# A change to a kernel

A Trainium2 kernel in raw Bass. Each change is traced through the code before it is run; then its result is given, and at the end why.

## The inputs

From the reference program:

~~~python
D_MODEL = 1024
BATCH = 1
SEQ = 512
DEPTH = 1
CHUNK = 64
Q_BLOCK = 128
N_MEM = 256
HEAD_DIM = 64
A_HEADS = 4
A_QK_DIM = HEAD_DIM
A_V_DIM = 2 * HEAD_DIM
B_HEADS = 8
B_DIM = HEAD_DIM
B_LEFT_CHUNKS = 8
B_BAND = B_LEFT_CHUNKS + 1
REL_CLIP = 128
C_HEADS = 4
C_DIM = 128
D_FF = 2816
ROPE_THETA = 10000.0
EPS = 1e-6
NEG = -1e30
N_BRANCH = 3
A_Q = A_HEADS * 2 * A_QK_DIM
A_V = A_HEADS * A_V_DIM
B_W = B_HEADS * B_DIM
C_W = C_HEADS * C_DIM
BRANCH_W = 512
IN_COLS = 2 * A_Q + A_V + 3 * B_W + C_W
_first_inputs = first_inputs
_narrow_inputs = first_inputs
MEM_LEN = 256
NSA_HEADS = 16
NSA_KV_GROUPS = 4
NSA_HPG = NSA_HEADS // NSA_KV_GROUPS
CMP_LEN = 32
CMP_STRIDE = 16
CMP_HIDDEN = 256
SEL_BLOCK = 64
SEL_TOPK = 8
WINDOW = 512
ROPE_THETA_2 = 500000.0
ROPE_DIM = HEAD_DIM // 4
RNN_WIDTH = D_MODEL
RNN_BLOCKS = 16
RNN_BLOCK_DIM = RNN_WIDTH // RNN_BLOCKS
CONV_WIDTH = 4
RGLRU_C = 8.0
XATTN_HEADS = 4
XATTN_WIDTH = XATTN_HEADS * HEAD_DIM
D_FF_2 = 4 * D_MODEL
def setup_inputs(seed=0):
    out = dict(first_inputs(seed))
    for name, value in second_inputs(seed + 1).items():
        if name != "x":
            out[name + "_2"] = value
    return out
def setup_inputs(seed=0):
    import zlib
    import numpy as np
    out = dict(_drawn_inputs(seed))
    spreads = {}
    factors = {'mem_2': 8.0,
     'g_mix_2': 8.0,
     'w_in_2': 8.0,
     'cmp_pos_k_2': 8.0,
     'cmp_pos_v_2': 64.0,
     'w_cmp_k1_2': 8.0,
     'w_cmp_k2_2': 8.0,
     'w_cmp_v1_2': 8.0,
     'w_cmp_v2_2': 8.0,
     'conv_w_2': 64.0,
     'conv_b_2': 64.0,
     'w_rg_a_2': 64.0,
     'b_rg_a_2': 64.0,
     'w_rg_i_2': 64.0,
     'b_rg_i_2': 64.0,
     'rg_lambda_2': 64.0,
     'g_mem_2': 8.0,
     'w_mem_kv_2': 8.0,
     'w_xo_2': 8.0,
     'w_o_2': 8.0,
     'g_mlp_2': 64.0,
     'g_final_2': 8.062,
     'w_up_2': 6.456,
     'w_down_2': 5.896}
    for name, (base, spread) in spreads.items():
        noise = np.random.default_rng([zlib.crc32(name.encode()), seed]).standard_normal(out[name].shape)
        drawn = base * np.exp(spread * noise) if base else spread * noise
        out[name] = __import__('jax').numpy.asarray(drawn.astype(out[name].dtype))
    for name, factor in factors.items():
        out[name] = (out[name] * factor).astype(out[name].dtype)
    return out
~~~

## The kernel

This version passes the check below. Parts that the changes do not touch are left out, as marked.

~~~python
import math
from contextlib import ExitStack
import numpy as np
import concourse.bass as bass
from concourse import mybir
F32 = mybir.dt.float32
F32R = mybir.dt.float32r
ACT = mybir.ActivationFunctionType
ALU = mybir.AluOpType
AX = mybir.AxisListType
P = 128
T = 512
# ... lines 13 to 15 left out
MEM = 256
# ... lines 17 to 22 left out
NCMP = 31
NC32 = 32
HD = 64
LAMBDA_INIT = 0.8 - 0.6 * math.exp(-0.3 * 0)
VEC_COLS = {}
# ... lines 28 to 52 left out
        at, n = CST_COLS[name]
# ... lines 54 to 81 left out
def build(nc, a, out):
    ctx = ExitStack()
    with ctx:
        sem = lambda name: ctx.enter_context(nc.semaphore(name))
        BASE, TAIL, END = 16512, 224640, 229344
        top = [BASE]
        peak = [0]
        def place(name, shape, dt=F32, at=None):
            size = 4
            for n in shape[1:]:
                size *= n
            off = top[0] if at is None else at
            t = nc.alloc_sbuf_tensor_at(name, shape, dt, offset=off)
            if at is None:
                top[0] += (size + 31) // 32 * 32
                peak[0] = max(peak[0], top[0])
                assert top[0] <= END, (name, top[0])
            return t
        cst = place("cst", [P, NCST])
        ones = place("ones", [P, P])
        top[0] = (top[0] + 2047) // 2048 * 2048
        xT_at = top[0]
# ... lines 104 to 109 left out
        mk_at = top[0]
        mkT = place("mkT", [P, 4, MEM])
        mv = place("mv", [P, MT, 512])
        m2kT = place("m2kT", [P, 2, MEM])
        m2v = place("m2v", [P, MT, 256])
        norm_at = top[0]
# ... lines 116 to 119 left out
        arena = top[0]
        assert arena % 2048 == 0
        top[0] = TAIL
# ... lines 123 to 129 left out
        kcT = place("kcT", [P, 2, NC32])
        vcp = place("vcp", [P, 4, HD])
        END = TAIL
        top[0] = arena
# ... lines 134 to 136 left out
        bias = place("bias", [P, T], at=S_at + 8192)
# ... lines 138 to 141 left out
        def V(name, c=0, n=1):
            at, _ = VEC_COLS[name]
            return vec[:, at + c:at + c + n]
# ... lines 145 to 148 left out
        mH = [place(f"mH{m}", [P, DC, MEM], F32R) for m in range(2)]
        mL = [place(f"mL{m}", [P, DC, MEM], F32R) for m in range(2)]
        tkM = place("tkM", [P, MT, 512])
        xin = place("xin", [P, TT, D], at=top[0])
        assert top[0] + 16384 <= END
        top[0] = arena
        gH = place("gH", [P, 16, T], F32R)
        gL = place("gL", [P, 16, T], F32R)
        act_t = [place(f"act_t{s}", [P, T]) for s in range(2)]
        prod = [place(f"prod{s}", [P, T]) for s in range(2)]
        acc_g = place("acc_g", [P, T])
# ... lines 160 to 167 stand in the diff
        PTr = place("PTr", [P, 4, 2, T], at=PT_at)
# ... lines 169 to 175 stand in the diff
        yL = place("yL", [P, DC, T], F32R, at=top[0] + 16384)
        yH = place("yH", [P, DC, T], F32R, at=arena)
        oH, oL = [], []
        for s in range(2):
# ... lines 180 to 184 left out
        top[0] = arena
# ... lines 186 to 190 left out
        w2c = place("w2c", [P, 2, 2, HD])
        kct = place("kct", [NCMP, 4, HD])
        crn = place("crn", [NCMP, 4, 4, 8])
        top[0] = arena
# ... lines 195 to 198 left out
        wrg = [place(f"wrg{s}", [P, DC, P]) for s in range(2)]
        xp = [place(f"xp{s}", [P, T + 4], at=norm_at + 2080 * s) for s in range(2)]
        rt2 = [place(f"rt2{s}", [P, T], at=norm_at + 4160 + 2048 * s) for s in range(2)]
        sp8 = place("sp8", [P, 8, 8], at=norm_at + 8256)
# ... lines 203 to 221 stand in the diff
        oxH = place("oxH", [P, 2, T], F32R)
        oxL = place("oxL", [P, 2, T], F32R)
        yx = place("yx", [P, DC, T])
        y2H = place("y2H", [P, DC, T], F32R, at=arena + 40960)
        y2L = place("y2L", [P, DC, T], F32R, at=arena + 57344)
        assert top[0] <= arena + 16384 + 8192 + 16384 + 8192
        ps = [ctx.enter_context(nc.psum_tensor(f"ps{b}", [P, T], F32)) for b in range(8)]
# ... lines 229 to 238 left out
        sq_ready, sq_used = sem("sq_ready"), sem("sq_used")
# ... lines 240 to 243 left out
        turn_full, turn_free = sem("turn_full"), sem("turn_free")
# ... lines 245 to 250 left out
        def stage(name, its, src, shp, banks, rel):
# ... lines 252 to 256 left out
            if rel[0] is None:
                count["s0"] += its
        def tok_stage(name, its, w, c0, step=512):
            src = [lambda i, h=h: rows(w)[:, 4 * h:4 * h + 4, bass.ds(i * step + c0, 512)] for h in range(2)]
            n_banks = MT if name in ("mk", "mv", "m2") else TT
            stage(name, its, src, [(4, 512)] * 2, range(n_banks), [None, n_banks - 1])
        def quad_stage(name, its, w, c0, step=512, off=256):
            stage(name, its, [cols_of(w, c0, step), cols_of(w, c0 + off, step)], [(8, 256)] * 2, range(4), [1, 3])
# ... lines 265 to 267 left out
        def ffn_stages(n, wg, wu, wd):
            for half, (c0, its, nk) in enumerate(((0, 6, 12), (1536, 5, 10))):
                stage(f"up{n}{half}", its, [cols_of(wg, c0, 256), cols_of(wu, c0, 256)], [(8, 256)] * 2, range(4), [1, 3])
# ... lines 271 to 276 left out
        for n, name in enumerate(("aq", "ak", "av", "bq", "bk", "bv", "cq")):
# ... lines 278 to 291 left out
        stage("qx", 1, [cols_of(W2, 4656, 0), cols_of(W2, 2560, 0, 48)], [(8, 256), (8, 48)], range(4), [1, 2])
# ... lines 293 to 296 left out
        for half in range(2):
# ... lines 298 to 316 left out
        G0, at = {}, 0
# ... lines 318 to 320 left out
        PREP, ta, ca = {}, 0, 0
        for n, tiles, chunks in (("mk", MT, 4), ("m2", 0, 2), ("aq", 4, 4), ("ak", 4, 4), ("oa", 0, 4), ("bq", 4, 4),
                                 ("bk", 4, 4), ("cq", 4, 4), ("q0", 4, 4), ("q1", 4, 4), ("kk", 4, 4)):
            PREP[n] = (ta, ca)
            ta, ca = ta + tiles, ca + chunks
        PREP_N = {n: j for j, n in enumerate(("mk", "aq", "ak", "bq", "bk", "cq"))}
        red0, at = {}, 0
        for n, c in (("mk", MT), ("aq", 4), ("ak", 4), ("bq", 4), ("bk", 4), ("cq", 4)):
# ... lines 329 to 345 left out
        out_ready, acc_zero, qz_zero, vc_done, wrg_zero = (sem(x) for x in ("out_ready", "acc_zero", "qz_zero", "vc_done", "wrg_zero"))
        attn_at = {}
        atc = [0, 0, 0, 0]
        for n, its, steps, turns, maps, groups in (("A", 2, 16, 8, 2, 2), ("B", 4, 8, 8, 4, 1), ("C", 2, 8, 8, 2, 2),
# ... lines 350 to 358 left out
        def load_tile(sp, S, i, s):
            nk, nc_ = S["shp"][s]
            dst = wraw[s][:, 0:nk * nc_].rearrange("p (c n) -> p c n", c=nk)
            sp.dma_start(dst, S["src"][s](i)).then_inc(w_raw[s], 16)
        block = ctx.enter_context(nc.Block())
        @block.sync
        def _(sp):
# ... lines 366 to 384 left out
        def pool_squares(pool, j, first=False):
# ... lines 386 to 388 left out
            with pool.Fori(0, DC // 2) as i:
                for s in range(2):
                    pool.wait_ge(sq_ready, i * 2 + (8 * j + s + 1))
                    pool.wait_ge(sq_used, i * 2 + (8 * j + s + 2))
                    pool.tensor_tensor(acc[:, :], acc[:, :], sqb[s][:, :], ALU.add).then_inc(sq_used, 1)
        @block.gpsimd
        def _(pool):
            pool.memset(ones[:, :], 1.0).then_inc(pool_cst, 1)
            pool.memset(eps[:, :], EPS).then_inc(pool_cst, 1)
            pool.memset(kcT[:, :, :], 0.0).then_inc(pool_cst, 1)
            pool.memset(vcp[:, :, :], 0.0).then_inc(pool_cst, 1)
# ... lines 400 to 405 stand in the diff
                    if h < 6:
                        pool.wait_ge(o_free, O_RING + attn_at["B"]["O0"])
                    else:
                        pool.wait_ge(s_masked, attn_at["B"]["S0"] + 8 * ((h - 4) // 2))
# ... lines 410 to 420 left out
            with pool.Fori(0, DC) as i:
                for s, a_ in enumerate((acc, acc_g)):
                    pool.wait_ge(sq_ready, i * 2 + (8 * NORM["final"] + s + 1))
                    pool.wait_ge(sq_used, i * 2 + (8 * NORM["final"] + s + 2))
                    pool.tensor_tensor(a_[:, :], a_[:, :], sqb[s][:, :], ALU.add).then_inc(sq_used, 1)
# ... lines 426 to 438 left out
                pool.memset(wrg[m][:, :, :], 0.0).then_inc(wrg_zero, 1)
            pool.wait_ge(wrg_zero, 2)
            for m, n in enumerate("ai"):
                w = a[f"w_rg_{n}_2"][0].rearrange("(c b) i j -> b i c j", b=2)
# ... lines 443 to 451 stand in the diff
            pool.dma_start(xT[:, :, :].rearrange("p c t -> p (c t)"), spill).then_inc(spill_back, 16)
            pool_squares(pool, NORM["g_mlp"])
            pool_squares(pool, NORM["g_final"])
        class Order:
            def __init__(self, eng, sem_):
                self.eng, self.sem, self.n, self.i, self.per = eng, sem_, 0, None, 0
            def __call__(self, ins):
                ins.then_inc(self.sem, 1)
                self.n += 1
                self.eng.wait_ge(self.sem, self.n if self.i is None else self.i * self.per + self.n)
# ... lines 462 to 480 left out
        def act_split(act, S, s, i):
# ... lines 482 to 484 left out
            if S["rel"][s] is None:
# ... lines 486 to 488 left out
            act.activation(whi[s][:, :], wraw[s][:, :], ACT.Copy).then_inc(w_hi[s], 1)
# ... lines 490 to 496 left out
        def step_of(kind, t):
            if kind == "A":
# ... lines 499 to 507 left out
        def width(kind, m, qt):
            if m == "c":
                return 4 * NC32
            return MEM if kind in ("C", "X") else P * (qt + 1)
        def turned(kind, t):
            return kind != "A" or t % 2 == 1
        def turn_no(kind, t):
            return t // 2 if kind == "A" else t
        def last_of_map(kind, t):
            if kind == "A":
# ... lines 518 to 521 left out
        class Step:
            def __init__(self, name, i, t, k):
                A = attn_at[name]
# ... lines 525 to 528 left out
                self.s = i * A["n"] + A["S0"] + t
# ... lines 530 to 533 left out
                self.u = i * A["turns"] + A["T0"] + turn_no(kind, t)
                self.tbank = ps[self.u % 2]
                ends = [x for x in range(t, A["n"]) if last_of_map(kind, x) is not None]
# ... lines 537 to 557 left out
        def pe_attention(pe, names, q_of, k_of, v_of):
            seq, lag = steps(names)
            last = len(seq) - 1
            for slot in range(len(seq) + lag):
                if slot <= last:
                    e = seq[slot]
                    if e.s >= S_RING:
                        pe.wait_ge(s_masked, e.s + 1 - S_RING)
                    if e.m == "c":
                        for q in range(TT):
                            mm = pe.matmul(e.bank[:, q * NC32:(q + 1) * NC32], q_of(e, q), k_of(e, NC32), start=True, stop=True)
                    else:
                        mm = pe.matmul(e.bank[:, 0:e.n], q_of(e, e.qt), k_of(e, e.n), start=True, stop=True)
                    mm.then_inc(s_full, 1)
                t = slot - lag
                if t >= 0 and seq[t].turned:
                    e = seq[t]
                    pe.wait_ge(s_norm, e.s + 1)
                    pe.wait_ge(t_free, e.u + 1)
                    if e.m == "c":
                        for q in range(TT):
                            mm = pe.transpose(e.tbank[0:NC32, q * P:(q + 1) * P], e.Sm[:, q * NC32:(q + 1) * NC32], ident)
                    else:
                        for kc in range(e.n // P):
                            mm = pe.transpose(e.tbank[:, kc * P:(kc + 1) * P], e.Sm[:, kc * P:(kc + 1) * P], ident)
                    mm.then_inc(t_full, 1)
                for te in ((t - 2, t - 1, t) if t == last else (t - 2,)):
                    if te < 0 or not seq[te].ends_map:
                        continue
                    e = seq[te]
                    pe.wait_ge(t_free, e.u + T_RING + 1)
                    if e.starts_group:
                        pe.wait_ge(o_free, e.G + 1)
                    v_of(e, e.pt(), e.obank).then_inc(pv_done, 1)
        def act_attention(act, names, o_to):
            seq, lag = steps(names)
            last = len(seq) - 1
            for slot in range(len(seq) + lag - 1):
                if slot <= last:
# ... lines 597 to 600 left out
                    else:
# ... lines 602 to 604 left out
                        act.activation(e.Sm[:, 0:e.n], e.Sm[:, 0:e.n], ACT.Exp, bias=st[:, 8 + e.c:9 + e.c],
                                       scale=-1.0, accum_out=st[:, 12 + e.c:13 + e.c]).then_inc(s_exp, 1)
                t = slot - (lag - 1)
                if t >= 0 and seq[t].turned:
                    e = seq[t]
                    dst = e.pt()
# ... lines 611 to 613 left out
                    if e.m == "c":
                        src, dst = e.tbank[0:NC32, :], dst[e.h % 2][0:NC32, :]
                    elif paired(e.kind):
                        src, dst = e.tbank[:, 0:e.n], dst[e.h % 2][:, 0:e.n]
                    else:
                        src = e.tbank[:, 0:e.n].rearrange("p (c q) -> p c q", c=nk)
                        dst = dst[:, 0:nk, e.qt * P:(e.qt + 1) * P]
                    act.activation(dst, src, ACT.Copy).then_inc(t_free, 1)
                for te in ((t - 4, t - 3, t - 2, t - 1, t) if t == last else (t - 4,)):
# ... lines 623 to 634 left out
                    act.activation(o_to(e), e.obank[:, :], ACT.Copy).then_inc(o_free, 1)
        def dve_attention(dve, order, names, mask_of, gate_of=None):
            seq, lag = steps(names)
            last = len(seq) - 1
            for slot in range(len(seq) + 1):
                if slot <= last:
# ... lines 641 to 643 left out
                    if e.m == "c":
# ... lines 645 to 647 left out
                        dve.tensor_tensor(v, v, st[:, 32:36].unsqueeze(2).broadcast_to([P, TT, NC32]), ALU.subtract).then_inc(s_masked, 1)
# ... lines 649 to 660 left out
                if slot:
# ... lines 662 to 664 left out
                    if e.m == "c":
# ... lines 666 to 669 left out
                        dve.tensor_tensor(v, v, st[:, 44:48].unsqueeze(2).broadcast_to([P, TT, NC32]), ALU.mult).then_inc(s_norm, 1)
# ... lines 671 to 686 left out
        def attention_over(eng, name):
            A = attn_at[name]
            eng.wait_ge(t_free, T_RING + A["T0"] + A["its"] * A["turns"])
            eng.wait_ge(o_free, O_RING + A["O0"] + A["its"] * A["groups"])
# ... lines 691 to 761 left out
        def pe_sums(pe, name):
            j = NORM[name]
            pe.wait_ge(sq_used, 2 + 8 * (j + 1))
# ... lines 765 to 771 left out
        def pe_sums_pair(pe):
            j = NORM["g_mix"]
            pe.wait_ge(sq_used, 2 + 8 * (j + 1))
            for m, a_ in enumerate((acc, acc_g)):
                pe_stat(pe, j, a_, 4 + 3 * m)
        def pe_turn(pe, name, cols, nchunks, tiles=TT, src=None):
            t0, c0 = PREP[name]
# ... lines 779 to 784 left out
            for c in range(nchunks):
                if c0 + c >= 4:
                    pe.wait_ge(turn_free, c0 + c - 3)
                for t in range(tiles):
                    mm = pe.transpose(ps[4 + (c0 + c) % 4][:, t * P:(t + 1) * P], cols(t, c), ident)
                mm.then_inc(turn_full, 1)
        def turns_over(name):
            nc.tensor.wait_ge(turn_free, PREP[name][1] + 4)
# ... lines 793 to 818 left out
        def pv_a(e, src, ob):
# ... lines 820 to 825 left out
        def pv_pair(ob, qt, nk, val, src, start=True, stop=True):
            for kc in range(nk):
                for h in range(2):
                    mm = nc.tensor.matmul(ob[HD * h:HD * h + HD, qt * P:(qt + 1) * P], val(h, kc), src[h][:, kc * P:(kc + 1) * P],
                                          start=start and kc == 0, stop=stop and kc == nk - 1)
            return mm
        def pv_b(e, src, ob):
            return pv_pair(ob, e.map, e.map + 1, lambda h, kc: Vt[:, kc, e.i * P + HD * h:e.i * P + HD * h + HD], src)
# ... lines 834 to 838 left out
        def pv_nx(e, src, ob):
            if e.kind == "X":
                return pv_pair(ob, e.map, MT, lambda h, kc: m2v[:, kc, (2 * e.i + h) * HD:(2 * e.i + h + 1) * HD], src)
            g, x = 2 * int(e.name[1]) + e.map // 9, e.map % 9
            if x == 0:
                for h in range(2):
                    mm = nc.tensor.matmul(ob[HD * h:HD * h + HD, :], vcp[:, g, :], src[h][:, :], start=True, stop=False)
                return mm
# ... lines 847 to 854 stand in the diff
            pe.wait_ge(cmp_in, 64)
            for m in range(2):
                for hc in range(2):
                    for k in range(16):
# ... lines 859 to 864 left out
                for g in range(4):
                    for hc in range(2):
                        mm = pe.matmul(ps[6 + m][0:NCMP, g * HD:(g + 1) * HD], hid[:, hc, g * NCMP:(g + 1) * NCMP],
# ... lines 868 to 870 left out
            for aa in range(2):
                mm = pe.transpose(ps[6][:, 256 + aa * NC32:256 + aa * NC32 + NCMP],
                                  kct[:, 2 * aa:2 * aa + 2, :].rearrange("p g d -> p (g d)"), ident[0:NCMP, 0:NCMP])
# ... lines 874 to 883 left out
        def _(pe):
# ... lines 885 to 913 left out
            pe.wait_ge(turn_free, 6)
# ... lines 915 to 917 left out
                    between={("chunk", 2): lambda: pe_sums(pe, "mix")})
            pe_spread(pe, NORM["mix"] + 1, 5)
            pe_toks(pe, stages["ak"], 0, hH, hL, no_wait)
            pe_turn(pe, "aq", tk_cols, 4)
# ... lines 922 to 929 stand in the diff
            pe_toks(pe, stages["bk"], 0, hH, hL, no_wait)
            pe_turn(pe, "bq", tk_cols, 4)
# ... lines 932 to 938 stand in the diff
            turns_over("cq")
            pe_attention(pe, ["C"], lambda e, q: QT[:, e.i * 2 + e.h, toks(q)], lambda e, n: mkT[:, e.i * 2 + e.h, 0:n], pv_c)
            attention_over(pe, "C")
            for n in range(3):
# ... lines 943 to 968 left out
            S = stages["qx"]
# ... lines 970 to 982 left out
            pe_turn(pe, "kk", k2_cols, 4)
            pe.wait_ge(mm_free[2], free_after(S, 2, 0))
            pe.wait_ge(mm_free[3], free_before(S, 3, 0))
            for t in range(TT):
# ... lines 987 to 1001 stand in the diff
            S = stages["xo"]
            for s in range(2):
                pe.wait_ge(w_lo[s], S["k0"] + 1)
                for g in range(4):
# ... lines 1006 to 1028 left out
        def act_norm_scale(act, name):
            j = NORM[name]
            act.wait_ge(stat_full, j + 1)
            act.activation(st[:, 0:4], ps[4][:, 0:4], ACT.Sqrt, bias=eps[:, 0:1], scale=1.0 / D).then_inc(sd_ready, 1)
        def act_hset(act, name, src_ready, src):
            j = HSET[name]
            for c in range(DC):
                src_ready(c)
                act.activation(hH[:, c, :], src(c), ACT.Copy).then_inc(h_hi, 1)
# ... lines 1038 to 1041 left out
        def gain_of(name, c):
            if isinstance(c, int):
                return V(GAIN[name], c)
            return vec[:, bass.ds(c + VEC_COLS[GAIN[name]][0], 1)]
        def act_hi(act, name, c):
            act.activation(hH[:, c, :], xT[:, c, :], ACT.Copy, scale=gain_of(name, c)).then_inc(h_hi, 1)
        def act_sq(act, j, c, i=0):
            act.wait_ge(sq_used, i * 2 + (8 * j + c + 1))
            act.activation(sqb[c % 2][:, :], xT[:, i * 2 + c, :], ACT.Square).then_inc(sq_ready, 1)
        def act_ffn_up(act, n, half):
            S = stages[f"up{n}{half}"]
            g0 = G0[f"{n}{half}"]
            def body(i):
# ... lines 1055 to 1063 left out
                for g in range(2):
                    act.wait_ge(mm_free[2 + g], free_after(S, 2 + g, i))
                    act.activation(gH[:, i * 2 + g, :], prod[g][:, :], ACT.Copy).then_inc(g_hi, 1)
                act_split(act, S, 1, i)
            loop(act, S["its"], body)
        def act_down(act, key, j=None, nxt=None):
            pair = j == NORM["final"]
            S = stages[key]
            def body(i):
                for s in range(2):
                    act_split(act, S, s, i)
                    if j is not None:
                        act.wait_ge(mm_free[2 * s], free_after(S, 2 * s, i))
                        if pair:
                            for m in range(2):
                                act.wait_ge(sq_used, i * 4 + (8 * j + 2 * s + m + 1))
                                gain = {"scale": vec[:, bass.ds(i * 2 + (VEC_COLS["final_norm"][0] + s), 1)]} if m else {}
# ... lines 1081 to 1083 left out
                    if nxt is not None:
# ... lines 1085 to 1090 left out
        def act_quad(act, name, evac, after=None):
# ... lines 1092 to 1101 left out
        def act_tok_norm(act, name, tiles, heads, tkb):
            S = stages[name]
            t0, _ = PREP[name]
            r0 = red0[name]
            act.wait_ge(sq_used, 2 + 8 * (1 if name == "mk" else NORM["mix"] + 1))
            if name == "aq":
                act.wait_ge(diag_ready, NORM["mix"] + 1)
            for t in range(tiles):
                r = {} if name == "mk" else {"scale": st[:, 4 + t:5 + t]}
# ... lines 1111 to 1114 left out
                act.activation(tkb[:, t, :], ps[t][:, :], ACT.Copy, **r).then_inc(mm_free[t], 1)
            if name != "cq":
                act_split(act, S, 1, 0)
            for t in range(tiles):
                act.wait_ge(tok_red, r0 + t + 1)
                act.activation(nst[:, 1, t, 0:heads], nst[:, 0, t, 0:heads],
                               ACT.Sqrt, bias=eps[:, 0:1], scale=heads / 512.0).then_inc(tok_sd, 1)
            if name == "cq":
                act_split(act, S, 1, 0)
        def act_turned(act, name, n, dst, scale=1.0, w=T):
            _, c0 = PREP[name]
# ... lines 1126 to 1131 stand in the diff
                r = {} if r_at is None else {"scale": st[:, r_at + t:r_at + t + 1]}
                act.wait_ge(mm_full[t], full(S, t, i))
                act.activation(dst(t), src(t), ACT.Copy, **r).then_inc(mm_free[t], 1)
            act_split(act, S, 1, i)
        @block.scalar
        def _(act):
            act.wait_ge(pool_cst, 4)
            order = Order(act, act_step)
            for m in range(2):
# ... lines 1141 to 1143 left out
                act.activation(st[:, 68 + 2 * m:70 + 2 * m], st[:, 64 + 2 * m:66 + 2 * m], ACT.Sqrt, bias=eps[:, 0:1], scale=1.0 / D).then_inc(mem_sd, 1)
# ... lines 1145 to 1148 left out
            for s in range(2):
                act.wait_ge(w_raw[s], 16)
                act.activation(whi[s][:, :], wraw[s][:, :], ACT.Copy).then_inc(w_hi[s], 1)
            for m in range(2):
                for c in range(DC):
                    n = 4 * m + c // 2
                    act.wait_ge(mem_turned, n + 1)
                    act.activation(mH[m][:, c, :], ps[n % 4][:, (c % 2) * MEM:(c % 2 + 1) * MEM], ACT.Copy,
                                   scale=V("mem_norm" if m == 0 else "g_mem", c)).then_inc(mem_hi, 1)
# ... lines 1158 to 1161 left out
            act_turned(act, "mk", 4, lambda c: mkT[:, c, :], V("c_k"), MEM)
            act_split(act, stages["m2"], 0, 0)
            S = stages["m2"]
            for t in range(MT):
                act.wait_ge(mm_full[t], full(S, t, 0))
                act.activation(m2v[:, t, :], ps[t][:, 256:512], ACT.Copy)
                act.activation(tkM[:, t, 0:256], ps[t][:, 0:256], ACT.Copy).then_inc(mm_free[t], 1)
            act_split(act, S, 1, 0)
            act_turned(act, "m2", 2, lambda c: m2kT[:, c, :], 1.0, MEM)
# ... lines 1171 to 1176 left out
            act_norm_scale(act, "mix")
            for n, name in enumerate(("aq", "ak")):
                act_split(act, stages[name], 0, 0)
                if n:
                    act_turned(act, "aq", 4, lambda c: QT[:, c, :])
# ... lines 1182 to 1188 stand in the diff
            for n, name in enumerate(("bq", "bk")):
                act_split(act, stages[name], 0, 0)
                if n:
                    act_turned(act, "bq", 4, lambda c: QT[:, c, :], gs[:, 1:2])
                act_tok_norm(act, name, TT, 8, tk)
                if n == 0:
# ... lines 1195 to 1201 stand in the diff
            act_turned(act, "cq", 4, lambda c: QT[:, c, :], gs[:, 2:3])
            act_attention(act, ["C"], lambda e: oT[:, e.i * 2 + 8 + e.g, :])
            def split_o(n):
                if n == 2:
                    act.wait_ge(mm_full[3], full(stages["gate0"], 3, 3))
                for c in range(4):
                    act.activation(oH[n % 2][:, c, :], oT[:, 4 * n + c, :], ACT.Copy).then_inc(o_hi, 1)
            act.wait_ge(o_free, O_RING + attn_at["C"]["O0"] + 4)
            act.wait_ge(turn_free, PREP["cq"][1] + 4)
            split_o(0)
            split_o(1)
            for n in range(3):
                S = stages[f"gate{n}"]
                def body(i, S=S, n=n):
                    for g in range(2):
                        act.wait_ge(mm_free[g], free_after(S, g, i))
                        act.activation(sg[g][:, :], sg[g][:, :], ACT.Sigmoid,
                                       bias=vec[:, bass.ds(i * 2 + (VEC_COLS["b_gate"][0] + 8 * n + g), 1)]).then_inc(gate_done, 1)
                    act_split(act, S, 0, i)
                    act_split(act, S, 1, i)
                    if n == 2:
                        for g in range(2):
                            act.wait_ge(y_done, i * 2 + (g + 1))
                            act.activation(yH[:, i * 2 + g, :], y[:, i * 2 + g, :], ACT.Copy).then_inc(h_hi, 1)
# ... lines 1226 to 1228 left out
            def resid_evac(name, j, nxt):
                S = stages[name]
                def evac(i, b):
                    act.wait_ge(mm_free[b], free_after(S, b, i))
                    act.wait_ge(sq_used, 8 * j + 4 * i + b + 1)
# ... lines 1234 to 1243 left out
            act.activation(st[:, 56:60], st[:, 60:64], ACT.Sqrt, bias=eps[:, 0:1], scale=1.0 / D).then_inc(sd_ready, 1)
# ... lines 1245 to 1249 left out
            for m in range(2):
# ... lines 1251 to 1256 left out
                dst = kct[:, :, :] if m == 0 else vcp[0:NCMP, :, :]
                act.activation(dst, ps[6 + m][0:NCMP, 0:256].rearrange("p (g d) -> p g d", g=4), ACT.Copy).then_inc(cmp_copied, 1)
            act.wait_ge(cmp_turn, 1)
            act.activation(kcT[:, :, 0:NCMP], ps[6][:, 256:256 + 2 * NC32].rearrange("p (a n) -> p a n", a=2)[:, :, 0:NCMP], ACT.Copy)
            act.wait_ge(cmp_copied, 2)
            act.activation(lamw[:, 6:7], lamw[:, 4:5], ACT.Copy).then_inc(vc_done, 1)
            act_quad(act, "xr", lambda i, b: None)
            act.wait_ge(sp_in, 1)
            act.activation(sp8[:, 1, :], sp8[:, 0, :], ACT.Exp, scale=-1.0).then_inc(sp_exp, 1)
            for c in range(DC):
                for m, (t, n) in enumerate(((rg, "b_rg_a"), (gi, "b_rg_i"))):
                    act.wait_ge(rg_full, 2 * c + m + 1)
                    act.activation(t[:, c, :], ps[4 + 2 * (c % 2) + m][:, :], ACT.Sigmoid, bias=V(n, c)).then_inc(rg_sig, 1)
            act.wait_ge(sp_ready, 1)
            act.wait_ge(rg_sig, 16)
            for c in range(DC):
                act.activation(av[:, c, :], rg[:, c, :], ACT.Exp, scale=sp8[:, 6, c:c + 1]).then_inc(rg_a, 1)
                act.wait_ge(rg_a, c + 1)
                act.activation(rg[:, c, :], rg[:, c, :], ACT.Tanh, scale=sp8[:, 7, c:c + 1]).then_inc(rg_t, 1)
# ... lines 1276 to 1286 left out
            for n in range(2):
                act_split(act, stages["q"], 0, n)
                if n:
                    act_turned(act, "q0", 4, lambda c: q2[:, c, :], 0.125)
                act_plain_toks(act, "q", n, lambda t: tk2[:, t, :].rearrange("p (j g d) -> p g j d", g=2, j=4),
                               src=lambda t: ps[t][:, :].rearrange("p (g j d) -> p g j d", g=2, j=4), r_at=76)
            for n, name in enumerate(("ksv", "kwv")):
                S = stages[name]
                act_split(act, S, 0, 0)
                if n == 0:
                    act_turned(act, "q1", 4, lambda c: q2[:, 4 + c, :], 0.125)
                for t in range(TT):
                    act.wait_ge(mm_full[t], full(S, t, 0))
                    r = st[:, 76 + t:77 + t]
                    act.activation(tk2[:, t, 256 * n:256 * n + 256], ps[t][:, 0:256], ACT.Copy, scale=r)
                    act.activation(v2[:, t, 256 * n:256 * n + 256], ps[t][:, 256:512], ACT.Copy, scale=r).then_inc(mm_free[t], 1)
# ... lines 1303 to 1313 stand in the diff
            for c in range(2):
                act.activation(oxH[:, c, :], ox[:, c, :], ACT.Copy).then_inc(ox_hi, 1)
            act_quad(act, "m0", gate_evac("m0"))
            S = stages["xo"]
            for s in range(2):
                for g in range(4):
                    b = 4 * s + g
                    act.wait_ge(mm_full[b], full(S, b, 0))
                    act.activation(yx[:, b, :], ps[b][:, :], ACT.Copy).then_inc(mm_free[b], 1)
                act_split(act, S, s, 0)
            last_gate = gate_evac("m2g")
            def y2_hi(c):
                act.wait_ge(y2_done, c + 1)
                act.activation(y2H[:, c, :], yacc[:, c, :], ACT.Copy).then_inc(h_hi, 1)
# ... lines 1328 to 1352 left out
            for c in range(DC):
                act.wait_ge(out_turned, c + 1)
                act.activation(xin[:, :, c * P:(c + 1) * P], ps[6 + c % 2][:, :].rearrange("p (q d) -> p q d", q=TT), ACT.Copy).then_inc(out_copied, 1)
# ... lines 1356 to 1380 left out
        def dve_norm_chunks(dve, name):
            j = HSET[name]
            for c in range(DC + 1):
                if c < DC:
                    if c >= 2:
                        dve.wait_ge(h_lo, 8 * j + c - 1)
                    dve.scalar_tensor_tensor(htmp[c % 2][:, :], xT[:, c, :], V(GAIN[name], c), ps[5][:, :],
# ... lines 1388 to 1412 left out
        def dve_down(dve, order, key, scale, nxt=None, factor=False):
            S = stages[key]
            def body(i):
                for s in range(2):
# ... lines 1417 to 1422 left out
                    dve.scalar_tensor_tensor(x_, src, scale, x_, ALU.mult, ALU.add).then_inc(mm_free[2 * s], 1)
# ... lines 1424 to 1441 left out
        def dve_tok_norm(dve, order, name, tiles, heads, tkb, rope=None):
            S = stages[name]
            t0, _ = PREP[name]
# ... lines 1445 to 1471 left out
        def dve_tok_rope(dve, order, name, stage_name, i):
            S = stages[stage_name]
            for t in range(TT):
# ... lines 1475 to 1479 left out
                for n, (x_, f_) in enumerate(((x1, c_), (x2, s_), (x2, c_), (x1, s_))):
                    ins = dve.tensor_tensor(rn[n][:, :, :], x_, f_, ALU.mult)
# ... lines 1482 to 1484 left out
                if t < TT - 1:
                    dve.wait_ge(tok_ready, PREP[name][0] + t + 1)
            dve_split(dve, S, 1, i)
        @block.vector
        def _(dve):
# ... lines 1490 to 1504 left out
            dve.tensor_reduce(lamw[:, 1:2], V("lam", 128, 64), AX.X, ALU.add).then_inc(lam_sum, 1)
            for m in range(2):
                dve.wait_ge(mem_sd, m + 1)
                order(dve.reciprocal(st[:, 72 + 2 * m:74 + 2 * m], st[:, 68 + 2 * m:70 + 2 * m]))
                for t in range(MT):
                    ins = dve.tensor_scalar(memx[m][:, t, :], memx[m][:, t, :], st[:, 72 + 2 * m + t:73 + 2 * m + t], None, ALU.mult)
                ins.then_inc(mem_norm_ready, 1)
# ... lines 1512 to 1552 left out
            def after_turns(name, v=None):
                dve.wait_ge(turn_free, PREP[name][1] + 4)
# ... lines 1555 to 1560 left out
            dve.wait_ge(o_free, O_RING + attn_at["B"]["O0"])
# ... lines 1562 to 1581 left out
            for n in range(3):
                S = stages[f"gate{n}"]
                def body(i, S=S, n=n):
# ... lines 1585 to 1589 left out
                    for g in range(2):
# ... lines 1591 to 1593 left out
                        dst = yc if n == 0 else gt[g][:, :]
                        dve.tensor_tensor(dst, sg[g][:, :], ps[2 + g][:, :], ALU.mult).then_inc(mm_free[2 + g], 1)
                        if n:
                            dve.wait_ge(mm_free[2 + g], free_after(S, 2 + g, i))
                            ins = dve.tensor_tensor(yc, yc, gt[g][:, :], ALU.add)
                            if n == 2:
                                ins.then_inc(y_done, 1)
# ... lines 1601 to 1649 left out
            def blocks(m):
                dve.wait_ge(z_in[m], 16 * 8)
                for k in range(16):
                    if m and not k:
                        dve.wait_ge(cmp_h, 2)
                    dve.tensor_scalar(RB[:, k, :, :], Z[m][:, :, 2 * k:2 * k + 16 * (NCMP - 1) + 1:16],
                                      V("pos_k" if m == 0 else "pos_v", k), None, ALU.add).then_inc(cmp_rb, 1)
# ... lines 1657 to 1669 left out
            for n, (x_, f_) in enumerate(((x1, c_), (x2, s_), (x2, c_), (x1, s_))):
                ins = dve.tensor_tensor(r_[n], x_, f_, ALU.mult)
# ... lines 1672 to 1679 left out
            dve.tensor_tensor(L(0), L(5), V("rg_lambda", 0, 8), ALU.max).then_inc(sp_in, 1)
            dve.wait_ge(xp_zero, 2)
            def conv(i, b):
# ... lines 1683 to 1688 left out
                for k in range(1, 4):
                    ins = dve.scalar_tensor_tensor(xc[:, c, :], xp[c % 2][:, k:T + k], w(k), xc[:, c, :], ALU.mult, ALU.add)
                    if k < 3:
                        order(ins)
                ins.then_inc(xc_ready, 1)
# ... lines 1694 to 1745 left out
            for g in range(2):
                dve.wait_ge(mm_full[g], full(S, g, 0))
                dve.scalar_tensor_tensor(qx[:, g, :], ps[g][:, :], 0.125, Rb, ALU.mult, ALU.mult).then_inc(mm_free[g], 1)
# ... lines 1749 to 1751 left out
            dve.wait_ge(mm_free[3], free_after(stages["qx"], 3, 0))
            order(dve.tensor_tensor(ng[:, :, 0:48:3], ng[:, :, 0:48:3], C("valid").unsqueeze(2).broadcast_to([P, TT, 16]), ALU.mult))
            dve_split(dve, stages["qx"], 1, 0)
            dve.wait_ge(turn_free, PREP["kk"][1] + 4)
# ... lines 1756 to 1760 left out
            for c in range(2):
                dve.wait_ge(ox_hi, c + 1)
                dve.tensor_tensor(oxL[:, c, :], ox[:, c, :], f32(oxH[:, c, :]), ALU.subtract).then_inc(ox_lo, 1)
            def merge(used, src, last):
                def work(c):
                    dve.tensor_tensor(src[:, c, :], src[:, c, :], sgm[c % 2][:, :], ALU.mult).then_inc(merged, 1)
                    dve.wait_ge(merged, used + c + 1)
                    ins = dve.tensor_tensor(yacc[:, c, :], yacc[:, c, :], src[:, c, :], ALU.add)
                    if last:
                        ins.then_inc(y2_done, 1)
# ... lines 1771 to 1808 left out
            for c in range(DC):
                if c >= 2:
                    dve.wait_ge(out_turned, c - 1)
                dve.scalar_tensor_tensor(htmp[c % 2][:, :], xT[:, c, :], V("g_final", c), ps[5][:, :], ALU.mult, ALU.mult).then_inc(h_tmp, 1)
# ... lines 1813 to 1819 left out
        at, n = VEC_COLS[name]
# ... lines 1821 to 1838 left out
    at = np.clip(np.arange(P)[:, None] + T - P - np.arange(T)[None, :], -P, P) + P
# ... lines 1840 to 1853 left out
~~~

## The check

Each version is built for the chip and then run in the instruction-level simulator with its race detector on. The run must end, and the outputs must be finite and agree with the reference within bounds. A version can fail by a data race, a semaphore race, a deadlock, NaN or inf, wrong values, a read of memory that it has not written, or a refusal by the build. The simulator fills memory that was never written with NaN and refuses most reads of bytes that still belong to an earlier tile. The race detector takes semaphore waits and drains, with what follows from them, as order. Queue order serves between TensorE's matmuls and transposes, except in the row-tile case below; on another engine it does not order a compute instruction's write after an earlier compute instruction's read, whatever the distance. It also counts as data races, when nothing orders them, two engines on one PSUM bank and 32-partition quadrant, reads included; two matmuls from different row tiles of one tiling mode into one bank and quadrant; and two Pool instructions in which different Q7 cores both read or both write the same 16 partitions, the cores being counted from each operand's start partition. A wait on an engine's compute instruction covers its earlier compute instructions. Most reads of SBUF or PSUM bytes last written under another tensor's name are refused, padding included.

## Change 1, to the kernel above

~~~diff
--- before.py
+++ after.py
@@ -160,8 +160,7 @@
         prod_junk = place("junk", [P, D], at=norm_at + 4096 + 2048)
         top[0] = arena
         oT = place("oT", [P, 12, T])
-        top[0] += 4096
-        bias4 = [bias] + [place(f"bias{s}", [P, T]) for s in range(1, 4)]
+        bias4 = [bias, place("bias1", [P, T])] + [place(f"bias{s}", [P, T], at=arena + (8 + s) * 2048) for s in (2, 3)]
         bias_raw = place("bias_raw", [P, 2, T], at=arena + 8 * 2048)
         PT_at = top[0]
         PT = [place(f"PT{s}", [P, TT, T]) for s in range(2)]
@@ -169,7 +168,7 @@
         tk = place("tk", [P, TT, T], at=PT_at)
         rtab = place("rtab", [P, 4, TT, HD], at=PT_at + 8192)
         QT = place("QT", [P, 4, T])
-        KT = place("KT", [P, 4, T])
+        KZ = place("KZ", [P, 8, T])
         Vt = place("Vt", [P, TT, 512])
         rt = [place(f"rt{s}", [P, T], at=norm_at + 4096 + 2048 * s) for s in range(2)]
         top[0] = arena + 24576
@@ -203,19 +202,21 @@
         gg = place("gg", [P, DC, T], at=xT_at)
         sgm = [place(f"sgm{s}", [P, T], at=norm_at + 2080 * s) for s in range(2)]
         yacc = xc
-        top[0] = arena + 24576
+        top[0] = arena + 16384
         PT2_at = top[0]
         top[0] += 16384
         PTr2 = place("PTnr", [P, 4, 2, T], at=PT2_at)
         tk2 = place("tk2", [P, TT, T], at=PT2_at)
         rn = [place(f"rn{s}", [P, 8, 8], at=PT2_at + 8192 + 256 * s) for s in range(4)]
-        kT2 = place("kT2", [P, 4, T])
+        kz = place("kz", [P, 8, T])
         yn = place("yn", [P, DC, T])
         PTc = [place("PTc0", [P, T]), place("PTc1", [P, T], at=S_at + 10240)]
         ng = place("ng", [P, TT, 48])
         ngT = place("ngT", [48, T], at=S_at)
         qx = place("qx", [P, 2, T])
-        ox = place("ox", [P, 2, T])
+        ox = qx
+        m2z = place("m2z", [P, 4, MEM])
+        kcz = place("kcz", [P, 4, NC32])
         q2 = place("q2", [P, DC, T], at=xT_at)
         v2 = place("v2", [P, TT, 512], at=mk_at)
         top[0] = arena + 16384
@@ -400,6 +401,9 @@
             pool.memset(diag[:, 0, 0:2], 0.0).then_inc(sq_used, 2)
             pool_squares(pool, 0)
             pool_squares(pool, 1)
+            pool.wait_ge(sq_used, 2 + 16)
+            for g in range(2):
+                pool.memset(KZ[64 - 64 * g:128 - 64 * g, g:8:2, :], 0.0).then_inc(qz_zero, 1)
             for h in range(8 + 2):
                 if h >= 2:
                     b = bias4[(h - 2) % 4]
@@ -443,9 +447,15 @@
                 for b in range(2):
                     pool.dma_start(wrg[m][64 * b:64 * b + 64, :, 64 * b:64 * b + 64], w[b]).then_inc(rg_in, 16)
             pool.wait_ge(y1_done, DC)
+            for g in range(2):
+                half, other = slice(64 * g, 64 * g + 64), slice(64 - 64 * g, 128 - 64 * g)
+                pool.memset(kz[other, g:8:2, :], 0.0).then_inc(qz_zero, 1)
+                pool.memset(m2z[other, g:4:2, :], 0.0).then_inc(qz_zero, 1)
+                pool.tensor_copy(m2z[half, g:4:2, :], m2kT[half, :, :]).then_inc(qz_zero, 1)
+                pool.memset(kcz[other, g:4:2, :], 0.0).then_inc(qz_zero, 1)
+                pool.tensor_copy(kcz[half, g:4:2, :], kcT[half, :, :]).then_inc(qz_zero, 1)
             for h in range(2):
-                if h:
-                    pool.wait_ge(qz_zero, h)
+                pool.wait_ge(qz_zero, 12 + h)
                 pool.memset(PTc[h][:, :], 0.0).then_inc(qz_zero, 1)
             pool.wait_ge(pv_done, PV_RING + attn_at["X"]["M0"])
             pool.wait_ge(spilled, 16)
@@ -847,8 +857,6 @@
             qt = (x - 1) % 4
             at = (256 if x >= 5 else 0) + g * HD
             return pv_pair(ob, qt, qt + 1, lambda h, kc: v2[:, kc, at:at + HD], src, start=False, stop=x == 8)
-        def rows_of(n):
-            return slice(HD * n, HD * n + HD)
         def toks(q):
             return slice(q * P, (q + 1) * P)
         def pe_compress(pe):
@@ -922,8 +930,9 @@
             pe_toks(pe, stages["av"], 0, hH, hL, no_wait)
             pe_turn(pe, "ak", tk_cols, 4)
             turns_over("ak")
-            pe_attention(pe, ["A"], lambda e, q: QT[rows_of(e.m), e.i * 2 + e.h, toks(q)],
-                         lambda e, n: KT[rows_of(e.m), e.i * 2 + e.h, 0:n], pv_a)
+            pe.wait_ge(qz_zero, 2)
+            pe_attention(pe, ["A"], lambda e, q: QT[:, e.i * 2 + e.h, toks(q)],
+                         lambda e, n: KZ[:, 2 * (e.i * 2 + e.h) + e.m, 0:n], pv_a)
             attention_over(pe, "A")
             pe_toks(pe, stages["bq"], 0, hH, hL, no_wait)
             pe_turn(pe, "oa", lambda t, c: oT[:, c, t * P:(t + 1) * P], 4)
@@ -932,7 +941,7 @@
             pe_toks(pe, stages["bv"], 0, hH, hL, no_wait)
             pe_turn(pe, "bk", tk_cols, 4)
             turns_over("bk")
-            pe_attention(pe, ["B"], lambda e, q: QT[rows_of(e.h), e.i, toks(q)], lambda e, n: KT[rows_of(e.h), e.i, 0:n], pv_b)
+            pe_attention(pe, ["B"], lambda e, q: QT[:, e.i, toks(q)], lambda e, n: KZ[:, 2 * e.i + e.h, 0:n], pv_b)
             attention_over(pe, "B")
             pe_toks(pe, stages["cq"], 0, hH, hL, no_wait)
             pe_turn(pe, "cq", tk_cols, 4)
@@ -987,15 +996,18 @@
                 mm = pe.transpose(ps[3][:, t * 48:(t + 1) * 48], ngT[:, t * P:(t + 1) * P], ident[0:48, 0:48])
             mm.then_inc(mm_full[3], 1)
             turns_over("kk")
+            pe.wait_ge(qz_zero, 14)
             def q_of(e, q):
                 if e.kind == "X":
-                    return qx[rows_of(e.h), e.i, toks(q)]
-                return q2[rows_of(e.h // 2), 4 * int(e.name[1]) + 2 * e.i + e.h % 2, toks(q)]
+                    return qx[:, e.i, toks(q)]
+                return q2[:, 4 * int(e.name[1]) + 2 * e.i + e.h % 2, toks(q)]
             def k_of(e, n):
                 if e.kind == "X":
-                    return m2kT[rows_of(e.h), e.i, 0:n]
+                    return m2z[:, 2 * e.i + e.h, 0:n]
                 aa = int(e.name[1])
-                return kcT[rows_of(e.h // 2), aa, :] if e.m == "c" else kT2[rows_of(e.h // 2), (2 if e.m == "w" else 0) + aa, 0:n]
+                if e.m == "c":
+                    return kcz[:, 2 * aa + e.h // 2, :]
+                return kz[:, 2 * ((2 if e.m == "w" else 0) + aa) + e.h // 2, 0:n]
             pe_attention(pe, ["N0", "N1", "X"], q_of, k_of, pv_nx)
             attention_over(pe, "X")
             pe_cols(pe, stages["m0"], QUAD, hh, hl, no_wait)
@@ -1126,6 +1138,15 @@
             for c in range(n):
                 act.wait_ge(turn_full, c0 + c + 1)
                 act.activation(dst(c), ps[4 + (c0 + c) % 4][:, 0:w], ACT.Copy, scale=scale).then_inc(turn_free, 1)
+        def act_turned_rows(act, name, dst, scale=None):
+            _, c0 = PREP[name]
+            for c in range(4):
+                act.wait_ge(turn_full, c0 + c + 1)
+                for g in range(2):
+                    r = slice(HD * g, HD * g + HD)
+                    ins = act.activation(dst[r, 2 * c + g, :], ps[4 + (c0 + c) % 4][r, :], ACT.Copy,
+                                         scale=1.0 if scale is None else scale[r, :])
+                ins.then_inc(turn_free, 1)
         def act_plain_toks(act, name, i, dst, tiles=TT, src=lambda t: ps[t][:, :], r_at=None):
             S = stages[name]
             for t in range(tiles):
@@ -1182,7 +1203,7 @@
                 act_tok_norm(act, name, TT, 8, tk)
             act_split(act, stages["av"], 0, 0)
             act_plain_toks(act, "av", 0, lambda t: Vt[:, t, :], r_at=4)
-            act_turned(act, "ak", 4, lambda c: KT[:, c, :])
+            act_turned_rows(act, "ak", KZ)
             act_attention(act, ["A"], lambda e: oT[:, 2 * e.i + e.g, :])
             act.wait_ge(oa_sq, 4)
             act.activation(oas[:, 1, :, :], oas[:, 0, :, :], ACT.Sqrt, bias=eps[:, 0:1], scale=1.0 / P).then_inc(oa_sd, 1)
@@ -1195,7 +1216,7 @@
                     act_turned(act, "oa", 4, lambda c: oT[:, c, :], gs[:, 0:1])
             act_split(act, stages["bv"], 0, 0)
             act_plain_toks(act, "bv", 0, lambda t: Vt[:, t, :], r_at=4)
-            act_turned(act, "bk", 4, lambda c: KT[:, c, :], V("b_k"))
+            act_turned_rows(act, "bk", KZ, V("b_k"))
             act_attention(act, ["B"], lambda e: oT[:, e.i + 4, :])
             act_split(act, stages["cq"], 0, 0)
             act_tok_norm(act, "cq", TT, 4, tk)
@@ -1303,11 +1324,11 @@
                 act_split(act, S, 1, 0)
             S = stages["qx"]
             act_split(act, S, 0, 0)
-            act_turned(act, "kk", 4, lambda c: kT2[:, c, :])
+            act_turned_rows(act, "kk", kz)
             act.wait_ge(mm_full[3], full(S, 3, 0))
             act.activation(ng[:, :, :], ps[3][:, 0:192].rearrange("p (q n) -> p q n", q=TT), ACT.Sigmoid).then_inc(mm_free[3], 1)
             act_split(act, S, 1, 0)
-            act.wait_ge(qz_zero, 2)
+            act.wait_ge(qz_zero, 14)
             act_attention(act, ["N0", "N1", "X"],
                           lambda e: ox[:, e.i, :] if e.kind == "X" else yn[:, 4 * int(e.name[1]) + 2 * e.g + e.i, :])
             act.wait_ge(o_free, O_RING + attn_at["X"]["O0"] + 2)
~~~

### Trace

1. Hunks in diff order.
- Hunk 1 drops the 4096-byte gap after `oT`. It puts `bias1` directly after `oT`, and `bias2`/`bias3` at arena+20480 and +22528.
- Hunk 2 replaces `KT` [P,4,T] with `KZ` [P,8,T].
- Hunk 3 moves `PT2_at` to arena+16384, replaces `kT2` by `kz` [P,8,T], aliases `ox = qx`, and adds `m2z` and `kcz`.
- Hunk 4 adds two Pool memsets of `KZ` after `sq_used >= 18`.
- Hunk 5 adds ten Pool instructions after `y1_done`, and the `PTc` memsets now wait for 12 and 13.
- Hunk 6 removes `rows_of`.
- Hunks 7 to 9 make the score matmuls of A, B, N and X contract over 128 partitions, with waits on `qz_zero` of 2 and 14.
- Hunk 10 adds `act_turned_rows`; hunks 11 to 13 use it, and ACT's wait becomes 14.

2. Space, first attention phase, relative to the arena. Before: `oT` to 24576, gap to 28672, three biases to 34816, `PT` to 51200, `QT` to 59392, `KT` to 67584, `Vt` to 75776. After: `oT` 24576, `bias1` 26624, `PT` 43008, `QT` 51200, `KZ` (16384 bytes) 67584, `Vt` 75776. The end is unchanged.

3. Space, second phase. Before: `kT2` 40960–49152, `yn` to 65536, `PTc0` 67584, `ng` 68352, `qx` 72448, `ox` 76544. After: PT2 16384–32768, `kz` 32768–49152, `yn` to 65536, `PTc0` 67584, `ng` 68352, `qx` 72448, `m2z` (4096) 76544, `kcz` (512) 77056. The growth is 512 bytes. The arena is a multiple of 2048, and the limit is TAIL = 109·2048+1408. The old end is 37·2048+768 past the arena and the new one 37·2048+1280. If the old one fits, the arena is at most 72·2048, and then the new end leaves at least 128 bytes. It fits.

4. Do `bias2`/`bias3` collide with `oT` chunks 10 and 11? A writes `oT[:, 2*e.i+e.g]`, 0 to 3; B writes 4 to 7; C writes `e.i*2+8+e.g`, 8 to 11. `bias_raw` covers 16384–20480, ending where `bias2` starts. Pool first writes a bias at h=2 after `o_free >= O_RING + attn_at["B"]["O0"]`, so A is over. DVE last reads `bias3` in B. ACT's writes of chunks 10 and 11 come in C, after PE's `attention_over(pe, "B")`, which rests on the masked scores. Names also agree: each chunk is written as `oT` before it is read as `oT`.

5. Pool's memset of `KZ` (51200–67584) against older tenants. In the FFN phase `gL` covers 32768–65536 and `act_t` 65536–69632. The guard is `sq_used >= 2 + 16`, the end of square sets 0 and 1. Which norms those are is in left-out lines, but `pool_squares(pool, 1)` precedes and `pe_sums(pe, "mix")` waits for `2 + 8*(j+1)`. If mix is 1, the last square needs the last residual column, hence the last down matmul that read `gL`. `act_t` was consumed before those matmuls. The ordering is transitive through DVE, ACT and Pool.

6. Pool cores. `KZ[64:128]` starts at 64, so cores 0–3 serve partitions 64–127, whereas a full-height instruction gives these to cores 4–7. The Trainium skill's GPSIMD page says consecutive Pool instructions do not order different cores. The earlier full-height adds are completed by the added wait on 18. The second memset covers partitions 0–63 on cores 0–3, which are other partitions. The next bias addition waits for `o_free`, which A reaches only after PE's `qz_zero >= 2`. Nothing is left unordered.

7. Pool's second group. Before it, the full-height `wrg` memsets are waited on by `wrg_zero >= 2`. For g=0: memset `kz[64:128]`, memset `m2z[64:128]`, copy `m2z[0:64]`, memset `kcz[64:128]`, copy `kcz[0:64]`. For g=1 the halves swap. Every one has cores 0–3, and each partition block always meets the same core, reads of `m2kT` and `kcT` included. The count goes 2 + 10 = 12; `PTc[0]` (full height) waits for 12, `PTc[1]` for 13, and the last value is 14. PE and ACT wait for 14, which is reachable, so there is no cycle. The operands are all SBUF and same-partition, legal for Pool.

8. Do those writes hit live data? `kz` lies on an RNN buffer at 32768–49152 and `m2z` on part of `wrg`. `y1_done >= DC` means all eight final products are done, after PE's gate matmuls and ACT's exponentials. The exact RNN placements are left out. `kcT` was written by ACT before its sigmoids, which DVE waited on, so the chain covers `kcT` too. `m2kT` at mk_at+8192 is outside `v2`, which spans exactly 8192 bytes from `mk_at`.

9. `tk2`, `rn` and `PTr2` move down 8192 bytes. `tk2` is now at 16384–24576. RNN buffers of 16384 bytes would make old and new positions part of one buffer, the new one its earlier chunks; `yacc = xc` appears to sit at arena–16384. The lines that place and guard it are left out. `rtab` moves from 43008 to 34816, still in `gL`, and both positions are chunks used in the second half; the guard of its first writes is left out.

10. Later tenants. `oxH`/`oxL` at 16384–24576 now overlap `PTr2`. ACT writes `oxH` after `o_free >= O_RING + attn_at["X"]["O0"] + 2`, so every PV matmul has finished. `yx` at 24576–40960 overlaps `kz`, but is written after `xo` matmuls. `oH` is likewise written after C is over.

11. Does `ox = qx` lose queries? ACT writes `ox[:, e.i, :]` after `pv_done` for X group i. Those PV matmuls follow, on PE, all score matmuls of i that read `qx[:, i]`. Group 0's output touches only chunk 0, while scores of i=1 read chunk 1. The alias is one object, so the name is the same for the `ox_hi` reads.

12. Values. ACT writes `dst[r, 2*c+g]` for rows 64g; Pool zeroes rows of the other half at `g:8:2`. For c=1, g=1: rows 64–127 of chunk 3 live, rows 0–63 zero. A reads `2*(e.i*2+e.h)+e.m`, the old rows `e.m` of chunk `e.i*2+e.h`. B reads `2*e.i+e.h`, N reads `2*(…)+e.h//2`, `kcz` reads `2*aa+e.h//2`, and all match. The other half of `QT`, `q2`, `qx` is finite, fully written data times zero. Every element of `KZ`, `kz`, `m2z` and `kcz` is written under its own name. The zeros in `KZ` survive from A to B, because B's turns write only live halves.

13. `act_turned_rows` reads PSUM at partitions 0 and 64 and writes SBUF at the same ones, with `scale[r, :]` of the same start; only the second increments `turn_free`, and it covers the first. Rewriting `KZ` for B follows `turn_full` for "bk", which PE issues after A. No printed line still names `KT`, `kT2` or `rows_of`.

14. Weighing. No fault is found on printed lines. The riskiest new access is Pool's half-height memset of `KZ` over `gL`, closed by `pool.wait_ge(sq_used, 2 + 16)`; next are `kz` and the shifted `tk2` over RNN buffers, closed by `pool.wait_ge(y1_done, DC)` for the former and by unseen guards for the latter. The forecast is a pass, with a race from the moved buffers as the remaining doubt.

Verdict before the run: it passes the check (chance of passing: 80 in 100).

### Result

The version passed the check. It also gave the right result on a Trainium2 chip.

## Why change 1 passed

A near version deadlocked:

~~~text
DeadlockException: Deadlock detected!
simulate(): machine quiescent with 15 timeline(s) still parked — deadlock:
  Core 0: PL waits for an instruction of its own.
  The program has branches, so an instruction said to be still to come may never run.
  Core 0: PL is stuck at I-822 (EventSemaphore, just before kernel.py:461): qz_zero (Sem202) is 12 and must be >= 13. PL I-823 (Memset, kernel.py:461) would add 1, but comes
~~~

From that version to this one:

~~~diff
--- before.py
+++ after.py
@@ -457,6 +457,4 @@
             for h in range(2):
                 pool.wait_ge(qz_zero, 12 + h)
-            for h in range(2):
-                pool.wait_ge(qz_zero, 8 + h)
                 pool.memset(PTc[h][:, :], 0.0).then_inc(qz_zero, 1)
             pool.wait_ge(pv_done, PV_RING + attn_at["X"]["M0"])
~~~

The easiest place to break is Pool's wait on a semaphore that only Pool increments. Before the `PTc` loop, `qz_zero` gets 2 from the `KZ` memsets and 5 × 2 = 10 from the `kz`, `m2z` and `kcz` instructions, so 12. In the passing version each pass of `for h in range(2):` runs `pool.wait_ge(qz_zero, 12 + h)` and then the memset of `PTc[h]`: wait 12, add to 13, wait 13, add to 14. PE and ACT then pass their waits for 14.

The near version left the first loop with the wait alone. It kept the memset in a second loop, behind `pool.wait_ge(qz_zero, 8 + h)`. At h=1 the first loop asks for 13 while the count is 12, and the instructions that would raise it further, the two `PTc` memsets, stand later on the same queue. The message says this: "qz_zero (Sem202) is 12 and must be >= 13", with the Memset after it. The rule comes from the code and the message: an engine cannot wait for its own later increment.

The 12 in the message also confirms the count of added instructions. The wait for 12 orders the full-height memset of `PTc[0]` after the half-height ones, whose cores count from start partition 64 in half of the cases. Whether dropping that wait would race is not run.

The trace in hindsight. Step 7 decided it: 2 + 10 = 12, then 13 and 14, which recounts correctly and agrees with the near version's message. Step 12 closes the value risk, since each zeroed half matches the index that PE reads, and step 3's end of 77056 with at least 128 bytes spare recounts. Steps 5, 8 and 9 rested partly on left-out lines: which norm is set 1, where the RNN buffers lie, and what guards the first writes of `rtab` and `tk2`. The pass settles these for the simulator's race detector. The correct chip run agrees, but one right result does not by itself prove each ordering.

To carry over. When a change adds increments to a semaphore that an engine both raises and waits on, count them up to each wait. Where only that engine increments it, check that every awaited value is reached by instructions standing before that wait on the same queue, loop pass by loop pass.
